# Row-maximum and softmax shift in the grouped-query attention scores: the scale operand of the fused reduce

A Trainium2 kernel in Tile, reviewed for correctness before it was run.

## The reference

~~~python
import jax, jax.numpy as jnp
from jax import lax
import numpy as np
D_MODEL = 1024
BATCH = 1
SEQ = 512
DEPTH = 2
GRID_W = 64
CTX_LEN = 256
HEAD_DIM = 64
NA_HEADS = 8
NA_WIDTH = NA_HEADS * HEAD_DIM
WIN_R = 8
WIN_C = 16
GQA_Q_HEADS = 8
GQA_KV_HEADS = 2
GQA_GROUP = GQA_Q_HEADS // GQA_KV_HEADS
GQA_WIDTH = GQA_Q_HEADS * HEAD_DIM
GQA_KV_WIDTH = GQA_KV_HEADS * HEAD_DIM
Q_BLOCK = 128
ROPE_THETA = 10000.0
ROT_AXIS = HEAD_DIM // 2
EPS = 1e-6
SPLIT_SIZES = (NA_WIDTH, NA_WIDTH, GQA_KV_WIDTH, GQA_KV_WIDTH,
               NA_WIDTH, GQA_WIDTH, NA_WIDTH, GQA_WIDTH, D_MODEL, D_MODEL)
KV_COLS = 2 * NA_WIDTH + 2 * GQA_KV_WIDTH
IN_COLS = sum(SPLIT_SIZES)
kernel_name = "hybrid_na_gqa_prefix_dit"
def _split(p, sizes):
    outs, off = [], 0
    for s in sizes:
        outs.append(p[..., off:off + s])
        off += s
    return outs
def _rmsnorm(x, g):
    xf = x.astype(jnp.float32)
    y = xf * lax.rsqrt(jnp.mean(xf * xf, axis=-1, keepdims=True) + EPS)
    return (y * g.astype(jnp.float32)).astype(x.dtype)
def _rope_axis(x, pos):
    half = ROT_AXIS // 2
    inv = 1.0 / (ROPE_THETA ** (jnp.arange(half, dtype=jnp.float32) / half))
    ang = pos.astype(jnp.float32)[:, None] * inv[None, :]
    cos = jnp.cos(ang)[None, :, None, :].astype(x.dtype)
    sin = jnp.sin(ang)[None, :, None, :].astype(x.dtype)
    x1, x2 = x[..., :half], x[..., half:]
    return jnp.concatenate([x1 * cos - x2 * sin, x2 * cos + x1 * sin], axis=-1)
def _rope_2d(x, pos_row, pos_col):
    return jnp.concatenate([_rope_axis(x[..., :ROT_AXIS], pos_row),
                            _rope_axis(x[..., ROT_AXIS:], pos_col)], axis=-1)
def _attend(q, k, v):
    s = jnp.einsum('bqkgd,btkd->bkgqt', q, k).astype(jnp.float32) * (HEAD_DIM ** -0.5)
    p = jax.nn.softmax(s, axis=-1).astype(v.dtype)
    return jnp.einsum('bkgqt,btkd->bqkgd', p, v)
def _na_latent(q, k, v, kc, vc, rpb, rows):
    B = q.shape[0]
    wr = min(WIN_R, rows)
    qg = q.reshape(B, rows, GRID_W, NA_HEADS, HEAD_DIM)
    kg = k.reshape(B, rows, GRID_W, NA_HEADS, HEAD_DIM)
    vg = v.reshape(B, rows, GRID_W, NA_HEADS, HEAD_DIM)
    cols = np.arange(GRID_W)
    cs = np.clip(cols - WIN_C // 2, 0, GRID_W - WIN_C)
    col_idx_np = (cs[:, None] + np.arange(WIN_C)[None, :]).astype(np.int32)
    col_off_np = (col_idx_np - cols[:, None] + (WIN_C - 1)).astype(np.int32)
    rws = np.arange(rows)
    rs = np.clip(rws - wr // 2, 0, rows - wr)
    row_idx_np = (rs[:, None] + np.arange(wr)[None, :]).astype(np.int32)
    row_off_np = (row_idx_np - rws[:, None] + (WIN_R - 1)).astype(np.int32)
    col_idx = jnp.asarray(col_idx_np)
    bias_all = rpb[:, row_off_np[:, :, None, None], col_off_np[None, None, :, :]]
    bias_all = jnp.transpose(bias_all, (1, 0, 3, 2, 4)).astype(jnp.float32)
    q_rows = jnp.transpose(qg, (1, 0, 2, 3, 4))
    scale = HEAD_DIM ** -0.5
    def row_block(args):
        qr, ridx, bias = args
        kb = jnp.take(kg, ridx, axis=1)
        vb = jnp.take(vg, ridx, axis=1)
        kw = jnp.take(kb, col_idx, axis=2)
        vw = jnp.take(vb, col_idx, axis=2)
        s_win = jnp.einsum('bchd,bicjhd->bhcij', qr, kw).astype(jnp.float32) * scale + bias[None]
        s_ctx = jnp.einsum('bchd,blhd->bhcl', qr, kc).astype(jnp.float32) * scale
        s = jnp.concatenate([s_win.reshape(B, NA_HEADS, GRID_W, wr * WIN_C), s_ctx], axis=-1)
        p = jax.nn.softmax(s, axis=-1).astype(v.dtype)
        p_win = p[..., :wr * WIN_C].reshape(B, NA_HEADS, GRID_W, wr, WIN_C)
        p_ctx = p[..., wr * WIN_C:]
        return (jnp.einsum('bhcij,bicjhd->bchd', p_win, vw)
                + jnp.einsum('bhcl,blhd->bchd', p_ctx, vc))
    out = lax.map(row_block, (q_rows, jnp.asarray(row_idx_np), bias_all))
    return jnp.transpose(out, (1, 0, 2, 3, 4)).reshape(B, rows * GRID_W, NA_WIDTH)
def _gqa_latent(q, k_all, v_all):
    B, S = q.shape[0], q.shape[1]
    nb = S // Q_BLOCK
    qb = q.reshape(B, nb, Q_BLOCK, GQA_KV_HEADS, GQA_GROUP, HEAD_DIM)
    qb = jnp.transpose(qb, (1, 0, 2, 3, 4, 5))
    out = lax.map(lambda qq: _attend(qq, k_all, v_all), qb)
    return jnp.transpose(out, (1, 0, 2, 3, 4, 5)).reshape(B, S, GQA_WIDTH)
def _merge(a_att, b_att, a_z, b_z, g_a, g_b, w_o_a, w_o_b, w_out):
    o_a = (a_att * jax.nn.silu(a_z)) @ w_o_a
    o_b = (b_att * jax.nn.silu(b_z)) @ w_o_b
    merged = jax.nn.sigmoid(g_a) * o_a + jax.nn.sigmoid(g_b) * o_b
    return merged @ w_out
def _layer(x, ctx, c, c_ctx, w_ada, b_ada, norm_g, w_in, q_norm_a, k_norm_a,
           q_norm_b, k_norm_b, rpb, w_o_a, w_o_b, w_out, pos_row, pos_col, update_ctx):
    B, S, _ = x.shape
    L = ctx.shape[1]
    rows = S // GRID_W
    mod_x = jax.nn.silu(c) @ w_ada + b_ada
    shift_x, scale_x, gate_x = jnp.split(mod_x[:, None, :], 3, axis=-1)
    mod_c = jax.nn.silu(c_ctx) @ w_ada + b_ada
    shift_c, scale_c, gate_c = jnp.split(mod_c, 3)
    hx = _rmsnorm(x, norm_g) * (1.0 + scale_x) + shift_x
    hc = _rmsnorm(ctx, norm_g) * (1.0 + scale_c) + shift_c
    px = hx @ w_in
    a_k, a_v, b_k, b_v, a_q, b_q, a_z, b_z, g_a, g_b = _split(px, SPLIT_SIZES)
    pc = hc @ (w_in if update_ctx else w_in[:, :KV_COLS])
    ca_k, ca_v, cb_k, cb_v = _split(pc[..., :KV_COLS], SPLIT_SIZES[:4])
    hs = lambda t, h: t.reshape(t.shape[0], t.shape[1], h, HEAD_DIM)
    qa = _rmsnorm(hs(a_q, NA_HEADS), q_norm_a)
    ka = _rmsnorm(hs(a_k, NA_HEADS), k_norm_a)
    va = hs(a_v, NA_HEADS)
    cka = _rmsnorm(hs(ca_k, NA_HEADS), k_norm_a)
    cva = hs(ca_v, NA_HEADS)
    a_att = _na_latent(qa, ka, va, cka, cva, rpb, rows)
    qb = _rope_2d(_rmsnorm(hs(b_q, GQA_Q_HEADS), q_norm_b), pos_row, pos_col)
    kb = _rope_2d(_rmsnorm(hs(b_k, GQA_KV_HEADS), k_norm_b), pos_row, pos_col)
    vb = hs(b_v, GQA_KV_HEADS)
    ckb = _rmsnorm(hs(cb_k, GQA_KV_HEADS), k_norm_b)
    cvb = hs(cb_v, GQA_KV_HEADS)
    k_all = jnp.concatenate([ckb, kb], axis=1)
    v_all = jnp.concatenate([cvb, vb], axis=1)
    b_att = _gqa_latent(qb, k_all, v_all)
    out_x = _merge(a_att, b_att, a_z, b_z, g_a, g_b, w_o_a, w_o_b, w_out)
    x_new = x + gate_x * out_x
    if update_ctx:
        _, _, _, _, c_aq, c_bq, c_az, c_bz, c_ga, c_gb = _split(pc, SPLIT_SIZES)
        cqa = _rmsnorm(hs(c_aq, NA_HEADS), q_norm_a)[:, :, :, None, :]
        c_a_att = _attend(cqa, cka, cva).reshape(B, L, NA_WIDTH)
        cqb = _rmsnorm(hs(c_bq, GQA_Q_HEADS), q_norm_b).reshape(
            B, L, GQA_KV_HEADS, GQA_GROUP, HEAD_DIM)
        c_b_att = _attend(cqb, ckb, cvb).reshape(B, L, GQA_WIDTH)
        out_c = _merge(c_a_att, c_b_att, c_az, c_bz, c_ga, c_gb, w_o_a, w_o_b, w_out)
        ctx = ctx + gate_c * out_c
    return x_new, ctx
def setup_inputs(seed: int = 0) -> dict:
    key = jax.random.key(seed)
    ks = jax.random.split(key, 16)
    f32 = jnp.float32
    nrm = lambda k, shape, s: jax.random.normal(k, shape, f32) * s
    return {
        "x": nrm(ks[0], (BATCH, SEQ, D_MODEL), 1.0),
        "c": nrm(ks[1], (BATCH, D_MODEL), 1.0),
        "ctx": nrm(ks[2], (BATCH, CTX_LEN, D_MODEL), 1.0),
        "c_ctx": nrm(ks[3], (D_MODEL,), 1.0),
        "w_ada": nrm(ks[4], (DEPTH, D_MODEL, 3 * D_MODEL), D_MODEL ** -0.5),
        "b_ada": nrm(ks[5], (DEPTH, 3 * D_MODEL), 0.02),
        "norm_g": 1.0 + nrm(ks[6], (DEPTH, D_MODEL), 0.05),
        "w_in": nrm(ks[7], (DEPTH, D_MODEL, IN_COLS), D_MODEL ** -0.5),
        "q_norm_a": 1.0 + nrm(ks[8], (DEPTH, HEAD_DIM), 0.05),
        "k_norm_a": 1.0 + nrm(ks[9], (DEPTH, HEAD_DIM), 0.05),
        "q_norm_b": 1.0 + nrm(ks[10], (DEPTH, HEAD_DIM), 0.05),
        "k_norm_b": 1.0 + nrm(ks[11], (DEPTH, HEAD_DIM), 0.05),
        "rpb": nrm(ks[12], (DEPTH, NA_HEADS, 2 * WIN_R - 1, 2 * WIN_C - 1), 0.1),
        "w_o_a": nrm(ks[13], (DEPTH, NA_WIDTH, D_MODEL), NA_WIDTH ** -0.5),
        "w_o_b": nrm(ks[14], (DEPTH, GQA_WIDTH, D_MODEL), GQA_WIDTH ** -0.5),
        "w_out": nrm(ks[15], (DEPTH, D_MODEL, D_MODEL), D_MODEL ** -0.5),
    }
def reference(x, c, ctx, c_ctx, w_ada, b_ada, norm_g, w_in, q_norm_a, k_norm_a,
              q_norm_b, k_norm_b, rpb, w_o_a, w_o_b, w_out):
    S = x.shape[1]
    t = jnp.arange(S, dtype=jnp.int32)
    pos_row = t // GRID_W
    pos_col = t % GRID_W
    for l in range(DEPTH):
        x, ctx = _layer(x, ctx, c, c_ctx, w_ada[l], b_ada[l], norm_g[l], w_in[l],
                        q_norm_a[l], k_norm_a[l], q_norm_b[l], k_norm_b[l], rpb[l],
                        w_o_a[l], w_o_b[l], w_out[l], pos_row, pos_col,
                        l < DEPTH - 1)
    return x
_drawn_inputs = setup_inputs
def setup_inputs(seed=0):
    import zlib
    import numpy as np
    out = dict(_drawn_inputs(seed))
    spreads = {}
    factors = {'b_ada': 3.645,
     'norm_g': 3.98,
     'q_norm_a': 8.0,
     'k_norm_a': 8.0,
     'q_norm_b': 8.0,
     'k_norm_b': 8.0,
     'rpb': 8.0}
    for name, (base, spread) in spreads.items():
        noise = np.random.default_rng([zlib.crc32(name.encode()), seed]).standard_normal(out[name].shape)
        drawn = base * np.exp(spread * noise) if base else spread * noise
        out[name] = __import__('jax').numpy.asarray(drawn.astype(out[name].dtype))
    for name, factor in factors.items():
        out[name] = (out[name] * factor).astype(out[name].dtype)
    return out
~~~

## The kernel before

This version passed the check below.

Parts that the change does not touch are left out, as marked.

~~~python
from contextlib import ExitStack
import concourse.bass as bass
import concourse.tile as tile
from concourse import mybir
from concourse._compat import with_exitstack
F32 = mybir.dt.float32
F32R = mybir.dt.float32r
BF16 = mybir.dt.bfloat16
F16 = mybir.dt.float16
AF = mybir.ActivationFunctionType
ALU = mybir.AluOpType
AX = mybir.AxisListType.X
DM = 1024
NLAT = 512
NCTX = 256
NTOK = NLAT + NCTX
HD = 64
GRID_W = 64
ROWS = 8
KT = DM // 128
EPS = 1e-6
NEG = -1.0e30
NP_NA = (8, 8)
NH_NA = 4
STAGE_T = (1, 2)
NP_GQ = (2, 4)
NH_GQ = (3, 4)
NT_NA = 2
P_LOG = 9.7
V_UP = 2.0 ** 14
NA_ACT = (1, 3)
P_UP = 2.0 ** 14
SPLIT_POOL = (1, 3)
GATES = (3, 3)
PRE_NA, PRE_GQ = 1, 2
ON_PE, ON_DVE = mybir.EngineType.PE, mybir.EngineType.DVE
ON_ACT, ON_POOL, ON_SP = mybir.EngineType.Activation, mybir.EngineType.Pool, mybir.EngineType.SP
AT = (2, 3)
PARTS = ((0, 1), (1, 2), (2, 3), (3, 5), (5, 7), (7, 8))
PART_AT = (0, 0, 1, 2, 3, 5)
TURN = (0, 2)
AKG, YB = ((0, 1, 2), (3, 4, 5)), 5
WT = (0, 1)
XB, RX = 6, 2
C_AK, C_AV, C_BKV, C_AQ, C_BQ, C_AZ, C_BZ, C_GA, C_GB = (
# ... lines 46 to 50 left out
class Parts:
    def __init__(self, pool, own):
        self.pool, self.own = pool, own
    def tile(self, shape, dtype, tag, name, bufs):
        if tag in self.own:
            return self.own[tag]
        return self.pool.tile(shape, dtype, tag=tag, name=name, bufs=bufs)
@with_exitstack
def hybrid_kernel(es: ExitStack, tc, x, ctx, cvec, w_ada, w_ada0, small, gvec, w_in, w_o_a, w_o_b, w_out,
                  bias_int, bias_edge, rope, ident_d, out):
    nc = tc.nc
    V, S, G, T = nc.vector, nc.scalar, nc.gpsimd, nc.tensor
    cp = es.enter_context(tc.tile_pool(name="cp", bufs=1))
    bigp = es.enter_context(tc.tile_pool(name="bigp", bufs=9))
    wp = es.enter_context(tc.tile_pool(name="wp", bufs=8))
    sp = es.enter_context(tc.tile_pool(name="sp", bufs=3))
    ztp = es.enter_context(tc.tile_pool(name="ztp", bufs=2))
    drp = es.enter_context(tc.tile_pool(name="drp", bufs=1, space=bass.MemoryType.DRAM))
# ... lines 69 to 72 left out
    def big(name):
        return bigp.tile([128, 3072], F32, tag="big", name=nm(name))
    pm = {}
    def ps_pool(stack, kind, bufs, cols):
        pool = tc.tile_pool(name=nm("ps" + kind), bufs=bufs, space=bass.MemoryType.PSUM, reuse_waits="tile")
# ... lines 78 to 90 left out
    def psw(n=512, kind="w"):
# ... lines 92 to 97 left out
        return pool.tile([128, cols], F32, tag=kind, name=nm("ps" + kind))[:, :n]
    x0, ctx0 = x[0], ctx[0]
    o_lat = out[0].rearrange("(r c) d -> c r d", c=GRID_W)
    xs1 = drp.tile([NLAT, DM], F32, name="xs1")
    zs = drp.tile([128, 4, NTOK], F32, name="zs")
    gd = [drp.tile([16, 128], F32, name=f"gd{i}") for i in range(2)]
    cd = drp.tile([16, 128], F32, name="cd")
    gs = [drp.tile([128, 4, NTOK], F32, name=f"gs{c}") for c in range(4)]
# ... lines 106 to 111 left out
    ident = cp.tile([128, 128], F32, name="ident")
    st_es = ExitStack()
    stp = st_es.enter_context(tc.tile_pool(name="stp", bufs=1))
    crow = stp.tile([16, 128], F32, name="crow")
    stg = stp.tile([68, 128], F32, name="stg")
# ... lines 117 to 119 left out
    npool = es_n.enter_context(tc.tile_pool(name="nrm", bufs=2, reuse_waits="tile"))
    def load_x(t):
        xe = npool.tile([128, DM + 1], F32, tag="x", name=nm("x"), bufs=XB)
# ... lines 123 to 132 left out
    def ada_load(k):
        w = (npool.tile([128, 2048], F32, tag="rawx", name=nm("rawx"), bufs=RX) if k % 2 == 0
# ... lines 135 to 137 left out
    def raw_tile():
        return wp.tile([128, 512], F32, tag="raw", name=nm("raw"), bufs=3)
# ... lines 140 to 149 left out
    ehalf = cp.tile([128, 32], F32, name="ehalf")
    G.memset(ehalf, -0.5)
    cth = stp.tile([16, 128], F32, name="cth")
    csl = stp.tile([16, 128], F32, name="csl")
    asum = cp.tile([128, 24, 2, 2], F32, name="asum")
    scol = stp.tile([128, 8, 32], F32, name="scol")
    gcol = cp.tile([128, 68], F32, name="gcol")
    bsc = cp.tile([128, 2, 8], F32, name="bsc")
    g32 = cp.tile([128, 2, 8], F32, name="g32")
    zero = stp.tile([128, 256], F32, name="zero")
# ... lines 160 to 168 left out
    def silu():
        V.scalar_tensor_tensor(csl, cth, 1.0, crow, ALU.add, ALU.mult)
        V.tensor_scalar(csl, csl, 0.5, None, ALU.mult)
    def silu_b():
# ... lines 173 to 175 left out
    def constants():
        pt = psw(68, "t")
        T.transpose(pt, stg, ident[0:68, 0:68])
        V.tensor_copy(gcol, pt)
        V.tensor_scalar(bsc, gcol[:, 0:32].rearrange("p (l a k) -> p l a k", l=2, a=2)[:, :, 1, :], 1.0, None, ALU.add)
        V.tensor_scalar(g32, gcol[:, 32:48].rearrange("p (l k) -> p l k", l=2), 32.0, None, ALU.mult)
    modc = cp.tile([128, 2, 2, 16], F32, name="modc")
    def mod_finish(l, sums, k0, k1):
        n = k1 - k0
        sh, sc = modc[:, l, :, k0:k1], modc[:, l, :, 8 + k0:8 + k1]
        row = lambda a: a.unsqueeze(1).to_broadcast([128, 2, n])
        V.tensor_tensor(sh, sums[:, 0].rearrange("p k v -> p v k"), row(gcol[:, 16 * l + k0:16 * l + k1]), ALU.add)
        if n == 1:
            V.scalar_tensor_tensor(sc, sums[:, 1].rearrange("p k v -> p v k"), bsc[:, l, k0:k1],
                                   row(g32[:, l, k0:k1]), ALU.add, ALU.mult)
        else:
            V.tensor_tensor(sc, sums[:, 1].rearrange("p k v -> p v k"), row(bsc[:, l, k0:k1]), ALU.add)
            V.tensor_tensor(sc, sc, row(g32[:, l, k0:k1]), ALU.mult)
    ada_row = []
    def ada_part(q):
# ... lines 196 to 202 left out
        def rest():
            row = npool.tile([128, 512], F32, tag="row", name=nm("row"), bufs=1)
# ... lines 205 to 207 left out
    def ada_turn(q):
# ... lines 209 to 214 left out
        def rest():
            sums = npool.tile([128, 2, 2, 2], F32, tag="sums", name=nm("sums"))
            V.tensor_reduce(sums.rearrange("p a f v -> p (a f) v") if m == 2 else sums[:, :, 0],
                            pt.rearrange("p (f j v) -> p f v j", f=2 * m, j=4)[:, :, 0:2, :], AX, ALU.add)
            mod_finish(0, sums[:, :, 0:m], k0, k1)
        return rest
    def ada_steps(l, tiles, halves, nv, pool, queue=None):
        cb = {}
        def load(h):
            cb[h] = pool.tile([128, 2, 512], F32, tag="cb", name=nm("cb"), bufs=1)
# ... lines 225 to 227 left out
        def load_tile(h, i):
            cb["w"] = pool.tile([128, 512], F32, tag="rawb", name=nm("rawb"), bufs=2)
            (queue or nc.sync).dma_start(cb["w"], w_ada[l, h, i])
        def dot(h, i, v):
# ... lines 232 to 234 left out
            o = w if v == nv - 1 else pool.tile([128, 512], BF16, tag="junk", name=nm("junk"), bufs=1)
            behind(ON_DVE, lambda: V.tensor_tensor_reduce(o, w, cb[h][:, v, :], 1.0, 0.0, ALU.mult, ALU.add,
                                                          asum[:, i, h, v:v + 1]))
        res = []
# ... lines 239 to 241 left out
    def ada_sum(a, b, nv):
        s = sp.tile([128, b - a, 2], F32, tag="as", name=nm("as"), bufs=1)
        V.tensor_tensor(s[:, :, 0:nv], asum[:, a:b, 0, 0:nv], asum[:, a:b, 1, 0:nv], ALU.add)
        return s
    def ada_mod(l):
        mod_finish(l, ada_sum(0, 16, 2).rearrange("p (a k) v -> p a k v", a=2), 0, 8)
    def ada_gate(l, nv, pool):
        g = sp.tile([128, 2, 8], F32, tag="ag", name=nm("ag"), bufs=1)
        n = 8 * nv
        V.tensor_tensor(g[:, 0:nv], ada_sum(16, 24, nv)[:, :, 0:nv].rearrange("p k v -> p v k"),
                        gcol[:, 52 + 8 * l:60 + 8 * l].unsqueeze(1).to_broadcast([128, nv, 8]), ALU.add)
        V.tensor_scalar(g[:, 0:nv], g[:, 0:nv], 0.5, None, ALU.mult)
        pt = psw(512, "t")
        T.transpose(pt[0:n, 0:128], g[:, 0:nv].rearrange("p v k -> p (v k)"), ident)
        gt = pool.tile([16, 128], F32, tag="agt", name=nm("agt"), bufs=1)
        S.copy(gt[0:n], pt[0:n, 0:128])
        nc.sync.dma_start(gd[l][0:n], gt[0:n])
    def make_hx(l, t, xt, hx, pool):
        full = pool.tile([128, 8, 128], F32, tag="full", name=nm("full"), bufs=1)
        ss = sp.tile([128, 1], F32, tag="ss1", name=nm("ss1"))
        S.activation(full.rearrange("p a b -> p (a b)"), xt, AF.Square, accum_out=ss)
        G.tensor_scalar(ss, ss, DM * EPS, None, ALU.add)
        G.tensor_tensor(ss, ss, ehalf[:, 0:1], ALU.pow)
        y = pool.tile([128, DM], F32, tag="y", name=nm("y"), bufs=2)
        V.tensor_scalar(y, xt, ss, None, ALU.mult)
        hp["late"] += [lambda h=h: turn_hx(l, t, y, h, hx, pool) for h in range(2)]
    def turn_hx(l, t, y, h, hx, pool):
        v = 0 if t < 4 else 1
        full = pool.tile([128, 4, 128], F32, tag="half", name=nm("half"), bufs=2)
# ... lines 271 to 281 left out
    def start_ss(t):
        junk = npool.tile([128, DM + 1], F32, tag="junk", name=nm("junk"), bufs=1)
        ss = npool.tile([128, 1], F32, tag="ss0", name=nm("ss0"), bufs=XB)
# ... lines 285 to 287 left out
        def rest():
            G.tensor_tensor(ss, ss, ehalf[:, 0:1], ALU.pow)
            scale(0)
            return lambda: scale(1)
# ... lines 292 to 298 left out
    def start_mod(k, n0, n1, eng=None):
        d = yT[k // 4].rearrange("p (k n) -> p k n", k=4)[:, k % 4, :]
        hi, lo = hx_k(hx0, 0, k), hx_k(hx0, 1, k)
        for v, (c0, c1) in enumerate(((n0, min(n1, 512)), (max(n0, 512), n1))):
            if c0 < c1:
                V.tensor_scalar(d[:, c0:c1], d[:, c0:c1], modc[:, 0, v, 8 + k:9 + k], modc[:, 0, v, k:k + 1],
                                ALU.mult, ALU.add)
        S.copy(R(hi[:, n0:n1]), d[:, n0:n1])
        return lambda e: e.tensor_tensor(R(lo[:, n0:n1]), d[:, n0:n1], hi[:, n0:n1], ALU.subtract)
    def split_hi(raw):
        hi = wp.tile([128, 512], F32R, tag="whi", name=nm("whi"), bufs=8)
        S.copy(hi, raw)
        return hi
    def split_lo(raw, hi, eng):
        lo = wp.tile([128, 512], F32R, tag="wlo", name=nm("wlo"), bufs=8)
        eng.tensor_tensor(lo, raw, F(hi), ALU.subtract)
        return hi, lo
    def load_w(src, col0, n, nk, lo_eng, k0=0, own=None, bufs=8):
        pool, x = (wp, "") if own is None else (own, "x")
        res = []
        for k in range(k0, k0 + nk):
            raw = raw_tile()
            nc.sync.dma_start(raw[:, :n], src[128 * k:128 * k + 128, col0:col0 + n])
            hi = pool.tile([128, 512], F32R, tag="whi" + x, name=nm("whi"), bufs=bufs)
            S.copy(hi[:, :n], raw[:, :n])
            lo = pool.tile([128, 512], F32R, tag="wlo" + x, name=nm("wlo"), bufs=bufs)
# ... lines 325 to 328 left out
    def load_w2(src, col0, nk, lo_eng):
        res = []
        for i in range(nk // 2):
# ... lines 332 to 334 left out
            hi = wp.tile([128, 512], F32R, tag="whi", name=nm("whi"), bufs=8)
            S.copy(hi, raw)
            lo = wp.tile([128, 512], F32R, tag="wlo", name=nm("wlo"), bufs=8)
# ... lines 338 to 375 left out
    def behind(engine, fn, after=None):
# ... lines 377 to 379 left out
        for i in nc.cur_bb.bb.instructions[n:]:
            if i.engine == engine:
                for last in after:
                    tc.add_manual_dep(i, last, mybir.DependencyInfo(
# ... lines 384 to 388 left out
    def run(fill, n):
        for _ in range(min(n, len(fill))):
            fill.pop(0)()
    def open_heads(stack, name, bufs):
        hp["p"] = stack.enter_context(tc.tile_pool(name=name, bufs=bufs, reuse_waits="tile"))
        hp["sq"] = [hp["p"].tile([128, 8, HD + 1], F32, name=nm("sq"), bufs=1) for _ in range(2)]
        for sq in hp["sq"]:
            V.memset(sq[:, :, HD:HD + 1], HD * EPS)
    def head_ss(ps, nh, ss):
        sq = hp["sq"][0]
        hp["sq"].reverse()
        S.activation(sq[:, :nh, 0:HD], ps.rearrange("p (h d) -> p h d", d=HD), AF.Square)
        V.tensor_reduce(ss, sq[:, :nh], AX, ALU.add)
    def head_pow(ss, n):
        G.tensor_tensor(ss, ss, ehalf[:, :n], ALU.pow)
    def head_rstd(ps, nh):
        ss = sp.tile([128, 8], F32, tag="ss8", name=nm("ss8"))
# ... lines 406 to 434 left out
    def evac_na(dst, perm, g, bufs=2, copy=None):
        def f(t, ps):
            y = hp["p"].tile([128, 512], F32, tag="y", name=nm("y"), bufs=bufs)
# ... lines 438 to 443 left out
        return f
    def size(v, junk, mx):
        S.activation(junk, v, AF.Abs)
        V.tensor_reduce(mx, junk, AX, ALU.max)
    def shrink(mx, s, row, post):
        pt = psw(512, "t")
        T.transpose(pt[0:1, 0:128], mx, ident)
        V.tensor_reduce(row, pt[0:1, 0:128], AX, ALU.max)
        T.matmul(pt[:, 128:129], row.to_broadcast([1, 128]), ident[0:1, 0:1], start=True, stop=True)
# ... lines 453 to 458 left out
    def rope_heads(npair, ps, rs, ta, tb, dst, t):
        nh, n = 2 * npair, 128 * npair
        y = hp["p"].tile([128, 512], F32, tag="ry", name=nm("ry"), bufs=2)
        mul_heads(y[:, :n], ps, rs, nh)
        r = hp["p"].tile([128, n], F32, tag=f"rr{npair}", name=nm("rr"), bufs=4 if npair == 1 else 3)
# ... lines 464 to 466 left out
        if tb is not None:
            G.tensor_tensor(yv, yv, tb.unsqueeze(1).to_broadcast([128, nh, 64]), ALU.mult)
            rg = r[:, :n].rearrange("p (g s j) -> p g s j", s=2, j=16)
            yg = y[:, :n].rearrange("p (g s j) -> p g s j", s=2, j=16)
            V.tensor_tensor(rg, rg, yg[:, :, ::-1, :], ALU.add)
        to_channels(r, npair, dst, t, False, None)
    def layer(l, hx, nxt, start):
# ... lines 474 to 478 left out
        W = w_in[l]
# ... lines 480 to 484 left out
        gk = cp.tile([128, 1], F32, name=nm("gk"))
# ... lines 486 to 490 left out
        def fill_chunks(col0, dst, spill, silu, eng):
            def evac(f, n0, n1, ps):
                if spill is None:
                    d = dst().rearrange("p (f n) -> p f n", f=4)[:, f, n0:n1]
                else:
                    d = ztp.tile([128, 512], F32, tag="zt", name=nm("zt"))[:, :n1 - n0]
                S.activation(d, ps, AF.Tanh, scale=0.5)
                if silu:
                    V.scalar_tensor_tensor(d, d, 1.0, ps, ALU.add, ALU.mult)
                if spill is not None:
                    (nc.sync if not first else G if silu else S).dma_start(spill[:, f, n0:n1], d)
# ... lines 502 to 558 left out
        def evac_a(f, n0, n1, ps):
            a = tg_part(0, f, n0, n1)
            V.scalar_tensor_tensor(a, a, 1.0, ps, ALU.add, ALU.mult)
        bgp_es = ExitStack()
        kav = big("ka").rearrange("p (j n) -> p j n", j=4)
        if first:
            w, pss = start()
            scale_gk()
            es_n.close()
# ... lines 568 to 570 left out
            def evac_ak(ts):
                n = 8 * len(ts)
                ss = sp.tile([128, 32], F32, tag="ss32", name=nm("ss32"), bufs=1)
                for i, t in enumerate(ts):
                    y = hp["p"].tile([128, 512], F32, tag="y", name=nm("y"), bufs=YB)
                    (V.tensor_copy if t % 2 else S.copy)(y, pss[t])
                    head_ss(y, 8, ss[:, 8 * i:8 * i + 8])
                    ys.append(y)
# ... lines 579 to 597 left out
        vsa = sp.tile([128, 4], F32, tag="vsa", name=nm("vsa"), bufs=1)
        vmx = sp.tile([128, 8], F32, tag="vmx", name=nm("vmx"), bufs=1)
# ... lines 600 to 638 left out
        if True:
            def softmax_tail(p, n, r, total, pieces, on_act=False):
                V.reciprocal(r, r)
                V.tensor_scalar(r, r, P_UP, None, ALU.mult)
                for i, (c0, c1) in enumerate(pieces):
                    if on_act:
                        S.activation(p[:, c0:c1], p[:, c0:c1], AF.Copy, scale=r[:, i:i + 1])
                    else:
                        V.tensor_scalar(p[:, c0:c1], p[:, c0:c1], r[:, i:i + 1], 0.0, ALU.mult, ALU.add,
                                        accum_out=total[:, 1:2])
            def transpose_split(blocks, n0=0, n1=512):
# ... lines 650 to 658 left out
                else:
                    hl = att["p"].tile([128, 1024], F16, tag="pt", name=nm("pt"), bufs=att["nt"])
# ... lines 661 to 664 left out
            def head_out(po, e, dst, eng=None, back=None):
                n = dst.shape[-1]
                m, o = 64 * e, 64 * (1 - e)
                t1 = att["p"].tile([128, 512], F32, tag="ho", name=nm("ho"), bufs=1)
                a = t1[m:m + 64, :n]
                if back is None:
                    S.copy(a, po[o:o + 64, :n])
                    V.tensor_tensor(a, po[m:m + 64, :n], a, ALU.add)
                else:
                    S.activation(a, po[o:o + 64, :n], AF.Copy, scale=back[o:o + 64])
                    V.scalar_tensor_tensor(a, po[m:m + 64, :n], back[m:m + 64], a, ALU.mult, ALU.add)
                (eng or G).tensor_tensor(dst, dst, a, ALU.mult)
            def turned(p, n, out, eng):
                if att["w"] == 512 and n == 512:
                    h = att["p"].tile([128, 2, n], F16, tag="hc", name=nm("hc"), bufs=1)
                else:
                    h = att["p"].tile([128, 2, n], F16, tag="h", name=nm("h"), bufs=att["nh"])
# ... lines 682 to 696 left out
            def k_tile(e, zero):
                kh = att["p"].tile([128, 768], F32R, tag=f"kh{e}", name=nm("kh"), bufs=1)
                kl = att["p"].tile([128, 768], F32R, tag=f"kl{e}", name=nm("kl"), bufs=1)
# ... lines 700 to 711 left out
            def stage_q(src, e):
                n = 768 if first else 512
                qs = att["p"].tile([128, n], F32R, tag=f"qs{e}", name=nm("qs"), bufs=1)
# ... lines 715 to 724 left out
            def ctx_scores(q, kh, kl, ct, late=True):
                pss = ps_score()
                for i in range(2):
                    scores(pss, q[:, 512 + 128 * i:640 + 128 * i], kh, kl,
                           [(256 * i, 256, cut(512, 768))])
                mx = sp.tile([128, 2], F32, tag="mx", name=nm("mx"), bufs=8)
                V.tensor_reduce(mx, pss.rearrange("p (i n) -> p i n", i=2), AX, ALU.max, negate=True)
                if late:
                    V.tensor_scalar(mx, mx, P_LOG, None, ALU.add)
                p = p_tile()
                r = sp.tile([128, 2], F32, tag="r", name=nm("r"), bufs=8)
                for i in range(2):
                    S.activation(p[:, 256 * i:256 * i + 256], pss[:, 256 * i:256 * i + 256], AF.Exp,
                                 bias=mx[:, i:i + 1], accum_out=r[:, i:i + 1])
                if not late:
                    softmax_tail(p, 512, r, mx, [(0, 256), (256, 512)])
                turned(p, 512, ct.rearrange("p a i k n -> p (a i k) n"), G)
                return ct, r
# ... lines 743 to 753 left out
            def p_tile():
                return att["p"].tile([128, att["w"]], F32, tag="p", name=nm("p"), bufs=att["np"])
            def ps_score(n=512):
                return psw(n, "s")
            def open_att(name, width, n_p, n_t, n_h):
                st = ExitStack()
                att["p"] = st.enter_context(tc.tile_pool(name=name, bufs=2, reuse_waits="tile"))
# ... lines 761 to 765 left out
            bint = att["p"].tile([128, 512], F32, tag="bint", name=nm("bint"), bufs=1)
            bedg = att["p"].tile([128, 512], F32, tag="bedg", name=nm("bedg"), bufs=1)
# ... lines 768 to 777 left out
            def na_scores(h, q, kh, kl):
# ... lines 779 to 781 left out
                for i in range(4):
                    pss = ps_score()
                    qi = q[:, 128 * i:128 * i + 128]
                    if i == 0:
                        scores(pss, qi, kh, kl, [(0, 128, cut(0, 128)), (128, 384, cut(384, 768))])
                    else:
                        o = 128 * (i - 1)
# ... lines 789 to 793 left out
                        for kk, b in ((kh, True), (kl, False)):
                            T.matmul(pss.rearrange("p (s n) -> p s n", s=2), qi, sl(kk), start=b, stop=not b)
                    p = p_tile()
                    mx = sp.tile([128, 2], F32, tag="mx", name=nm("mx"), bufs=8)
                    V.tensor_tensor_reduce(p[:, :512], pss, bedg if i == 0 else bint, -1.0, 3e38,
                                           ALU.add, ALU.min, mx[:, 0:1])
                    r = sp.tile([128, 2], F32, tag="r", name=nm("r"), bufs=8)
                    S.activation(p[:, :512], p[:, :512], AF.Exp, bias=mx[:, 0:1], scale=-1.0,
                                 accum_out=r[:, 0:1])
                    softmax_tail(p, 512, r[:, 0:1], mx, [(0, 512)], i in NA_ACT)
                    at = [(0, 64, 0), (448, 512, 64)] if i == 0 else [(128 * i - 64, 128 * i + 64, 0)]
                    turned(p[:, 256:512], 256, [(ht[:, :, a:b], n, n + b - a) for a, b, n in at], G)
# ... lines 806 to 830 left out
            def pipeline(fill, spread, scores_of, values_of, last=None, bg=[]):
                n = len(fill)
                prev = None
                for h in range(8):
                    att["bg"] = bg if h > 3 or pm["n"] == 1 else []
                    st = scores_of(h)
                    if prev is not None:
                        values_of(h - 1, prev)
                    run(fill, len(fill) - (n - n * min(h + 1, spread) // spread))
                    prev = st
                if last is not None:
# ... lines 842 to 849 left out
                j, e = h // 2, h % 2
                kh, kl = akt[e]
                stage_k(kav[:, j, :], e, kh, kl, False)
                q = stage_q(qav[:, j, :], e)
                st = na_scores(h, q, kh, kl)
                if not first:
                    return st, None
                o = 4096 + 1024 * (h % 2)
                ct = turns[:, o:o + 1024].rearrange("p (a i k n) -> p a i k n", a=2, i=2, k=2)
                return st, ctx_scores(q, kh, kl, ct, False)
            def values_of(dst, f, back, late):
                def g(h, st):
                    vsl = f(h, st[0])
                    if first:
                        e = h % 2
                        zv = dst.rearrange("p (f n) -> p f n", f=4)
                        ctx_values(st[1], vsl, zv[64 * e:64 * e + 64, h // 2, 512:768], e, back, late)
                return g
            bg = []
            pipeline(fill, 9, na_first, values_of(za, na_values, vsa[:, 1:2], False), bg=bg)
            tails = latest(ON_ACT, 6)
            na_es.close()
            open_ps(x=5)
            bp_es = ExitStack()
            open_heads(bp_es, f"bp{l}", 2)
            tabs = hp["p"].tile([128, 2, 2, 4, 64], F32, name=nm("tabs"), bufs=1)
            cosn = hp["p"].tile([128, 512], F32, tag="cosn", name=nm("cosn"), bufs=1)
            cosn = cosn.rearrange("p (a t n) -> p a t n", a=2, t=4)
            nc.sync.dma_start(cosn, rope)
            gbc = hp["p"].tile([128, 2, 64], F32, name=nm("gbc"), bufs=1)
            nc.sync.dma_start(gbc, gvec[:, 128 * l:128 * l + 128].to_broadcast([128, 128]))
            V.tensor_scalar(gbc[:, 1, :], gbc[:, 1, :], 8.0, None, ALU.mult)
            def make_tabs(i):
                for j in range(2):
                    V.tensor_tensor(tabs[:, i, j], cosn[:, j],
                                    gbc[:, i, :].unsqueeze(1).to_broadcast([128, 4, 64]), ALU.mult)
            make_tabs(1)
            vf = hp["p"].tile([128, 6, 128], F32, name=nm("vf"), bufs=1)
            vbig = big("vb")
            vb = vbig[:, 0:768].bitcast(F16).rearrange("p (t h q d) -> p t h q d", t=6, h=2, q=2)
            vs = vbig[:, 2944:2946]
            kbv = hp["p"].tile([128, 1, 768], F32, name=nm("kb"), bufs=1)
            gk = R(big("gk")).rearrange("p (a n) -> p a n", a=4)
            gkt = [(gk[:, 2 * e], gk[:, 2 * e + 1]) for e in range(2)]
            def evac_bkv(t, ps):
                rs = head_rstd(ps[:, 0:128], 2)
                if t < 4:
                    rope_heads(1, ps[:, 0:128], rs, tabs[:, 1, 0, t], tabs[:, 1, 1, t], kbv, t)
                else:
                    rope_heads(1, ps[:, 0:128], rs, gbc[:, 1, :], None, kbv, t)
                S.copy(vf[:, t, :], ps[:, 128:256])
            def split_vb():
                size(vf.rearrange("p t n -> p (t n)"), vbig[:, 1152:1920], vbig[:, 2946:2947])
                shrink(vbig[:, 2946:2947], vs, vbig[0:1, 2948:2949], 0.5)
                halves(vf.rearrange("p t (h d) -> p (t h) d", h=2), vb.rearrange("p t h q d -> p (t h) q d"),
                       vs[:, 0:1])
            bg = gate_steps((0,), hp["p"]) if first else []
            w = load_w2(W, C_BKV, KT, mix_lo)
            w_q = []
            def load_q():
                w_q.extend(load_w(W, C_BQ, 512, 4, bq_lo) + load_w(W, C_BQ, 512, 4, bq_lo, 4, hp["p"], 4))
            if first:
                load_q()
            else:
                behind(ON_ACT, load_q, tails)
            hp["lag"] = 3
            for t in range(6):
                tok_proj(w, 256, a_hx, t, evac_bkv)
                if t == 2:
                    behind(ON_DVE, lambda: make_tabs(0))
                run(bg, 1)
            hp["lag"] = 2
            qbv = big("qb").rearrange("p (j n) -> p j n", j=4)
            fill = in_order(gates[n_na:] + o_chunks("a", prepare, evac_a), first)
            run(fill, 2)
            def evac_bq(t, ps):
                rs = head_rstd(ps, 8)
                if t < 4:
                    rope_heads(4, ps, rs, tabs[:, 0, 0, t], tabs[:, 0, 1, t], qbv, t)
                else:
                    rope_heads(4, ps, rs, gbc[:, 0, :], None, qbv, t)
            for t in range(qt):
                tok_proj(w_q, 512, a_hx, t, evac_bq)
                run(bg, 2)
                if t == STAGE_T[0]:
                    split_vb()
                if t in STAGE_T:
                    e = STAGE_T.index(t)
                    stage_k(kbv[:, 0, :], e, gkt[e][0], gkt[e][1], True)
            zb = big("zb")
            for i in range(PRE_GQ * len(spans)):
                run(fill, 1)
                turn_late(1 if i == 0 else 0)
            bp_es.close()
            gq_es = open_att(f"gq{l}", 768, NP_GQ[l], 0, NH_GQ[l])
            open_ps(s=(2, 1024), v=(1, 512))
            if first:
                pm["v_for"] = (2,)
            nc.sync.dma_start(zb.rearrange("p (f n) -> p f n", f=4)[:, :, :ntok], zs[:, :, :ntok])
            V.memset(vbig[:, 2950:2951], -P_LOG)
            lift = vbig[:, 2950:2951].to_broadcast([128, 768])
            def gq_scores(q, kh, kl):
                ht = att["p"].tile([128, 4, 12, 128], F16, tag="ht", name=nm("ht"), bufs=2)
                r = att["p"].tile([128, 4], F32, tag="r4", name=nm("r4"), bufs=3)
                for i in range(4):
                    pss = ps_score(768)
                    scores(pss, q[:, 128 * i:128 * i + 128], kh, kl,
                           [(0, 512, cut(0, 512)), (512, 256, cut(512, 768))])
                    p = p_tile()
                    mx = sp.tile([128, 2], F32, tag="mx", name=nm("mx"), bufs=8)
                    V.tensor_tensor_reduce(p, pss, lift, -1.0, 3e38, ALU.add, ALU.min, mx[:, 0:1])
                    S.activation(p, pss, AF.Exp, bias=mx[:, 0:1], accum_out=r[:, i:i + 1])
                    turned(p, 768, ht[:, i], G if i in SPLIT_POOL else V)
                    run(att["bg"], 1)
                return ht, r
            def gq_values(h, st):
                ht, r = st
                e, kv = h % 2, h // 4
                def vsl(t):
                    return vb[:, t, kv].rearrange("p q d -> p (q d)")
                dst = zb.rearrange("p (f n) -> p f n", f=4)[64 * e:64 * e + 64, h // 2, 0:512]
                divide(psw(512, "t"), r, e, dst, vs[:, 1:2])
                po = psw(512, "t")
                pv = po.rearrange("p (i n) -> p i n", i=4)
                for k in range(6):
                    T.matmul(pv, vsl(k), ht[:, :, k, :], start=k == 0, stop=False)
                    T.matmul(pv, vsl(k), ht[:, :, 6 + k, :], start=False, stop=k == 5)
                head_out(po, e, dst, V if h == 7 else G)
                return vsl
            def gq_first(h):
                kh, kl = gkt[h // 4]
                q = stage_q(qbv[:, h // 2, :], h % 2)
                ht = gq_scores(q, kh, kl)
                if not first:
                    return ht, None
                if h % 2 == 0:
                    ct = vbig[:, 2432:2944].bitcast(F16).rearrange("p (a i k n) -> p a i k n", a=2, i=2, k=2)
                else:
                    ct = att["p"].tile([128, 2, 2, 2, 128], F16, tag="ct", name=nm("ct"), bufs=1)
                return ht, ctx_scores(q, kh, kl, ct)
            def early():
                for c in (1, 3):
                    tg[c] = big("tg")
                    load_tg(c)
                gated["b"] = hilo_tiles("gb")
                hilo(zb, gated["b"], range(3))
            own = {"cb": vbig[:, 1152:2176].rearrange("p (v n) -> p v n", v=2),
                   "junk": vbig[:, 2176:2432].bitcast(BF16)}
            bg = gate_steps((1,), Parts(att["p"], own)) if first else []
            pipeline(fill, 8, gq_first, values_of(zb, gq_values, vs[:, 1:2], True), early, bg)
            gq_es.close()
        with tc.tile_pool(name=f"mrg{l}", bufs=1, reuse_waits="tile") as mp:
            open_ps(x=5)
            extra = lambda name: mp.tile([128, 3072], F32, tag="extra", name=nm(name))
            gv = mp.tile([128, nv, DM], F32, tag="gate", name=nm("gate"), bufs=1)
            for v in range(nv):
                src = gd[l][8 * v:8 * v + 8].rearrange("k p -> (k p)").unsqueeze(0)
                nc.sync.dma_start(gv[:, v, :], src.to_broadcast([128, DM]))
            hilo(zb, gated["b"], [3], V, spans)
            mg = []
            def evac_b(f, n0, n1, ps):
                a, b = tg_part(0, f, n0, n1), tg_part(1, f, n0, n1)
                V.scalar_tensor_tensor(b, b, 1.0, ps, ALU.add, ALU.mult)
                V.tensor_tensor(a, a, b, ALU.add)
                hi, lo = [m[:, f % 4, n0:n1] for m in mg[f // 4]]
                S.copy(R(hi), a)
                V.tensor_tensor(R(lo), a, hi, ALU.subtract)
            chunks = o_chunks("b", None, evac_b)
            chunks[0][0]()
            for i in range(4):
                if i < 3:
                    chunks[i + 1][0]()
                if i % 2 == 0:
                    mg.append(hilo_tiles("m"))
                for piece in chunks[i][1]:
                    piece()
            nt = 6 if first else 4
            xv = [a.rearrange("p (t n) -> p t n", t=3) for a in (big("xt0"), extra("xt1"))]
            xts = []
            for t in range(nt):
                xt = xv[t // 3][:, t % 3, :]
                nc.sync.dma_start(xt, x_src(t) if first else xs1[128 * t:128 * t + 128, :])
                xts.append(xt)
            a_m = lambda part, k: mg[k // 4][part][:, k % 4, :]
            bg = ada_steps(1, range(16), (1,), 2, mp, G) + [lambda: ada_mod(1)] if first else []
            run(bg, 1)
            per_bg = -(-len(bg) // nt)
            for n in range(2):
                w = load_w(w_out[l], 512 * n, 512, KT, mix_lo)
                def evac_o(t, ps, n=n):
                    cs = slice(512 * n, 512 * n + 512)
                    t1 = mp.tile([128, 512], F32, tag="t1", name=nm("t1"), bufs=2)
                    V.tensor_tensor(t1, ps, gv[:, 0 if t < 4 else 1, cs], ALU.mult)
                    xt = xts[t]
                    V.tensor_tensor(xt[:, cs], xt[:, cs], t1, ALU.add)
                    if not first:
                        nc.sync.dma_start(o_lat[16 * t:16 * t + 16][:, :, cs], xt[:, cs])
                    elif n == 1:
                        if t < 4:
                            G.dma_start(xs1[128 * t:128 * t + 128, :], xt)
                        late.append(lambda: make_hx(1, t, xt, nxt(), mp))
                late = []
                if first and n == 1:
                    hp["lag"] = 2
                for t in range(nt):
                    if not first and n == 1 and t == nt - 1:
                        break
                    tok_proj(w, 512, a_m, t, evac_o)
                    run(bg, per_bg)
                    run(late, len(late))
                turn_late(0)
            if not first:
                for c0, c1 in ((0, 256), (256, 512)):
                    ws = [(hi[:, c0:c1], lo[:, c0:c1]) for hi, lo in w]
                    cs = slice(512 + c0, 512 + c1)
                    ps = psw(c1 - c0)
                    tok_mm(ps, ws, c1 - c0, a_m, nt - 1, 0, KT)
                    t1 = mp.tile([128, 512], F32, tag="t1", name=nm("t1"), bufs=2)[:, :c1 - c0]
                    V.tensor_tensor(t1, ps, gv[:, 0, cs], ALU.mult)
                    xt = xts[nt - 1]
                    V.tensor_tensor(xt[:, cs], xt[:, cs], t1, ALU.add)
                    (nc.sync if c0 else S).dma_start(o_lat[16 * nt - 16:16 * nt][:, :, cs], xt[:, cs])
    def in_turn(fn):
# ... lines 1073 to 1075 left out
    def start():
        w, pss, later = [], [], list(range(3, 6))
        def prod(k, t, part=None):
            if len(pss) <= t:
                pss.append(psw())
            hi, lo = [R(hx_k(hx0, i, k)[:, 128 * t:128 * t + 128]) for i in range(2)]
            if part != 1:
                T.matmul(pss[t], hi, w[k][0], start=k == 0, stop=False)
                T.matmul(pss[t], hi, w[k][1], start=False, stop=False)
            if part != 0:
                T.matmul(pss[t], lo, w[k][0], start=False, stop=k == KT - 1)
        def body():
            half1, los = [], []
# ... lines 1089 to 1222 left out
        in_turn(body)
        return w, pss
    hx1 = []
    def nxt():
# ... lines 1227 to 1231 left out
_INS = ['x', 'ctx', 'cvec', 'w_ada', 'w_ada0', 'small', 'gvec', 'w_in', 'w_o_a', 'w_o_b', 'w_out',
        'bias_int', 'bias_edge', 'rope', 'ident']
_OUTS = [((1, 512, 1024), 'float32')]
# ... lines 1235 to 1274 left out
def kernel(**inputs):
# ... lines 1276 to 1283 left out
    for name in _INS:
        a = _np.ascontiguousarray(inputs[name])
        arrays[f"in_{name}_dram"] = a
        args.append(nc.dram_tensor(f"in_{name}_dram", a.shape, _mybir.dt.from_np(a.dtype), kind="ExternalInput").ap())
    for i, (shape, dtype) in enumerate(_OUTS):
        dt = _mybir.dt.from_np(_np.dtype(dtype))
        args.append(nc.dram_tensor(f"out_{i}_dram", shape, dt, kind="ExternalOutput").ap())
# ... lines 1291 to 1296 left out
~~~

## The change

The grouped-query score loop finds each row's softmax shift in one fused VectorE pass over the score PSUM tile: add the `lift` column, scale, and take a running minimum into `mx`. The change passes the scale as a per-partition column, `ehalf[:, 0:1]`, which is already resident in SBUF, in place of an immediate. The exponential on ScalarE still takes its bias from `mx` and its row sum into `r`, so the rest of the pipeline keeps its shape.

~~~diff
--- before.py
+++ after.py
@@ -956,9 +956,9 @@
                     scores(pss, q[:, 128 * i:128 * i + 128], kh, kl,
                            [(0, 512, cut(0, 512)), (512, 256, cut(512, 768))])
                     p = p_tile()
                     mx = sp.tile([128, 2], F32, tag="mx", name=nm("mx"), bufs=8)
-                    V.tensor_tensor_reduce(p, pss, lift, -1.0, 3e38, ALU.add, ALU.min, mx[:, 0:1])
+                    V.tensor_tensor_reduce(p, pss, lift, ehalf[:, 0:1], 3e38, ALU.add, ALU.min, mx[:, 0:1])
                     S.activation(p, pss, AF.Exp, bias=mx[:, 0:1], accum_out=r[:, i:i + 1])
                     turned(p, 768, ht[:, i], G if i in SPLIT_POOL else V)
                     run(att["bg"], 1)
                 return ht, r
~~~

## The check

The check is the build for the chip, then a run in the instruction-level simulator with its race detector on. The run must end, and the outputs must be finite and agree with the reference within bounds. The ways it can end:

A. it passes
B. a data race: two accesses to the same memory (SBUF, PSUM or DRAM) that nothing orders, a PSUM bank conflict among them
C. a semaphore race: a wait that different increments can meet, or an increment or clear that is not ordered with a wait and can change what the wait sees
D. deadlock or hang: instructions wait on each other for ever, whether the build finds the cycle, the simulator stops, or the run times out
E. NaN or inf turns up in an output or on the way
F. wrong values: finite, but they differ from the reference by more than the check allows
G. a read of memory that was never written or still holds another tile's data, or an access out of bounds
H. the build refuses the kernel: no space, an operand or instruction that the hardware rules do not allow, or a check of the builder such as low-precision accumulation
I. the chip stops the program with an error

## The review, before the run

**What changed.** One call inside `gq_scores` changed, built 4 times per head, for 8 heads and 2 layers. Its fourth argument was the immediate `-1.0` and is now an access pattern, `ehalf[:, 0:1]`.

**Operand kind (least trusted).** The other `tensor_tensor_reduce` calls shown give plain numbers for both scale and start value: `1.0, 0.0` in `ada_steps` and `-1.0, 3e38` in `na_scores`. No shown line passes a column there.
- `[128, 1]` columns do appear in `tensor_scalar`, in `scalar_tensor_tensor` (`back[m:m + 64]`), and as an ACTIVATE's bias or scale.
- The Trainium skill's page on DVE scalar operands says the engine can read pointer scalars. Whether this builder accepts one as the reduce's scale is a separate question.
- The instruction already carries a PSUM tensor, an SBUF tensor, an fp32 start value and an accumulator output. If scale is a numeric field, the build stops at the first call, before anything runs.

**Value, if the operand is accepted.** `G.memset(ehalf, -0.5)` makes the column -0.5, not -1.
- The old code gave `mx = min(-(s - 9.7)) = 9.7 - max`, so the largest probability was e^9.7, about 16318, inside fp16 range.
- The new code gives `mx = 4.85 - max/2`, so the top exponent becomes `max/2 + 4.85`.
- The check's inputs multiply `q_norm_b` and `k_norm_b` by 8. A score is q·k/8 with elements near 8, so its spread is about 64·8/8 = 64. Over 768 keys the maximum is near 200.
- The exponent is then about 105, past the fp32 limit near 88.7, and far past ln 65504 = 11.09 for the F16 halves.
- `p` and `r` become inf, and the split or the division makes NaN. A later normalisation by `r` cannot repair this. The outcome would be E, not small wrong values.

**Ordering.**
- `ehalf` comes from the `bufs=1` pool `cp` and is written by the GpSimd memset at setup. The other uses shown, in `head_pow`, `make_hx` and `start_ss`, only read it. Tile would order the new read after that memset.
- `lift` is written by `V.memset(vbig[:, 2950:2951], -P_LOG)` before the loop. The pieces lent to `own` end at column 2432, and the even-head `ct` uses 2432 to 2944, so neither reaches column 2950.

**PSUM.**
- `pss` is the only PSUM tensor input; `lift` and `ehalf` are in SBUF, so the limit of one PSUM tensor input holds.
- Matmuls write `pss`, VectorE and then ScalarE read it, and the ACTIVATE needs `mx` from the reduce. Tile orders all of these, as before.

**Slots.** No tile is added. `mx` keeps 8 slots, `r4` 3 and `ht` 2, and the order of first writes is unchanged. No new slot cycle appears.

**Semaphores.** Tile generates them all. One more read of a long-written constant adds no loop or manual wait.

**Shapes and alignment.** `ehalf[:, 0:1]` is [128, 1], fp32, 4-byte aligned and starts at partition 0, as do `pss`, `p` and `lift`. The rule on two SBUF tensor inputs in different quadrants does not apply.

**Uninitialised reads.** The memset covers all 32 columns of `ehalf`. The reduce writes all 768 columns of `p` before `S.activation(p, pss, ...)` overwrites them.

**Weighing.** A pass is nearly excluded: a legal build still computes a shift that overflows. What remains is whether the builder takes the column at all. The consistent use of numeric literals in that position tips this towards a refusal.

A 2%, B 1%, C 0%, D 1%, E 40%, F 3%, G 1%, H 52%, I 0%.

Forecast: H

## The result

The version produced NaN or inf.

~~~text
NonfiniteError: dt.float32@pss_820_4210_set:[[1024, 128], [1, 768]]_acted has 173 nonfinite elements, 0.17598470052083331%
~~~

## Why

The cause is the fourth argument of the changed call: `V.tensor_tensor_reduce(p, pss, lift, ehalf[:, 0:1], 3e38, ALU.add, ALU.min, mx[:, 0:1])`. The column it passes is filled by `G.memset(ehalf, -0.5)`. The number it replaced was -1.0. The change therefore altered the value of the scale as well as the kind of operand.

**The arithmetic.** Write s for a score and max for the largest score of its row. `lift` holds -9.7, from `P_LOG = 9.7`.
- Before: mx = min(-(s - 9.7)) = 9.7 - max. The ACTIVATE `S.activation(p, pss, AF.Exp, bias=mx[:, 0:1], ...)` computes exp(s + mx), so its largest result is e^9.7, about 16318.
- After: mx = min(-0.5(s - 9.7)) = 4.85 - max/2. The row's largest exponent becomes max/2 + 4.85.

Fp32 exp overflows near 88.7, so any row with max above about 168 produces inf. The check's inputs multiply `q_norm_b` and `k_norm_b` by 8, which gives scores a spread of roughly 64. A maximum near 200 over 768 keys is then ordinary. An element overflows when s exceeds about 84 + max/2.

**The message.** It reports 173 nonfinite elements in an activated view of a `pss` tile, 128 partitions by 768 columns with a row step of 1024.
- `gq_scores` takes `ps_score(768)` from a pool opened with `s=(2, 1024)` and activates all 768 columns in one call. `ctx_scores` activates 256 columns at a time, and the shown `na_scores` activates `p`, not `pss`. The shape therefore points to the changed loop.
- 173 of 98304 is 0.176%, about 1.35 elements per row. With a spread of 64 and a maximum of 200 the threshold is about 184. A normal distribution puts about 1.6 of 768 scores above that. The estimate is rough but agrees.

The run stopped at this exponential. The F16 split and the division by `r` did not have to be reached. The builder accepted the column operand, since the simulator executed past it.

**The repair.** Put `-1.0` back in that argument. The result is the version before the change, which passed, so this cures the fault: the shift again removes the full row maximum. Passing a [128, 1] column that holds -1.0 should do the same (not run).

Raising or lowering `P_LOG` would not cure it. The half of max left in the exponent varies from row to row. Even rows that stay finite in fp32 leave the F16 range once max/2 + 4.85 exceeds 11.09, that is, for max above about 12.5.

Softmax is unchanged by any per-row shift in exact arithmetic, so only range is lost here. `lift`, the slots, the PSUM pools and the ordering have nothing to do with it.

**Not settled.** The message names neither layer nor head nor row, and does not separate inf from NaN. The score distribution is an estimate from the reference, not a measurement.

## On a chip

It would do harm on a chip too: the exponent passes the fp32 range, so `p` and the sums `r` would hold inf or a saturated value and spoil the attention output, with no error that any shown page would lead one to expect. This rests on the arithmetic of the code and on the Trainium skill's ScalarE activation page, which gives fp32 compute and an `exp` that overflows far positive; no chip run is shown.

## The review in hindsight

The review worked out the cause correctly: the column is -0.5, the shift becomes `4.85 - max/2`, and the exponent near 105 passes the fp32 limit. For the case that the operand is accepted it even wrote "The outcome would be E", then forecast H.

The step that went wrong is "The consistent use of numeric literals in that position tips this towards a refusal." It took the lack of another such call as evidence of a rule, and held a numeric-only field to be the likelier case without any line that says so.

The code pointed the other way. `V.tensor_scalar(p[:, c0:c1], p[:, c0:c1], r[:, i:i + 1], 0.0, ...)` passes a column and a number side by side. `scalar_tensor_tensor` takes `1.0` in some calls and `back[m:m + 64]` in another. In this builder a scalar argument of a VectorE call commonly takes either form, and the review had itself cited the page on pointer scalars.

The review was right that `p` becomes inf; the run stopped there, at the exponential, before the split or the division that the review expected to make NaN.

## What to carry to other kernels

When an immediate is replaced by a resident constant column, find the memset that fills the column and compare its value with the number that went away. For a softmax shift, recompute the largest exponent with the check's real input scales. A shift that removes only part of the row maximum is harmless on paper but can overflow in fp32, and the later division cannot undo that. Do not let the absence of a similar call outweigh a worked numeric failure when sibling instructions of the same engine accept both forms.
